# A change to a kernel

A Trainium2 kernel in raw Bass. Each change is traced through the code before it is run; then its result is given, and at the end why.

## The inputs

From the reference program:

~~~python
D_MODEL = 1024
BATCH = 1
SEQ = 512
DEPTH = 1
DEC_BATCH = 8
DEC_SEQ = 4
PAST_LEN = 4096
PAGE_SIZE = 128
RWKV_HEADS = 8
RWKV_HEAD_DIM = 64
RWKV_WIDTH = RWKV_HEADS * RWKV_HEAD_DIM
LORA_W = 64
LORA_A = 64
LORA_V = 32
LORA_G = 128
RWKV_SPLITS = (RWKV_WIDTH, 2 * RWKV_WIDTH, 3 * RWKV_WIDTH, 3 * RWKV_WIDTH + LORA_W, 3 * RWKV_WIDTH + LORA_W + LORA_A)
RWKV_COLS = 3 * RWKV_WIDTH + LORA_W + LORA_A + LORA_G
GN_EPS = RWKV_HEAD_DIM * 1e-5
CONV_WIDTH = 31
CONV_CH = 512
CONV_BUF = CONV_WIDTH - 1
N_MEM = 256
MEM_HEADS = 4
MEM_HEAD_DIM = 128
MEM_WIDTH = MEM_HEADS * MEM_HEAD_DIM
N_BRANCH = 3
OFF_GLU = RWKV_COLS
OFF_Q = OFF_GLU + 2 * CONV_CH
OFF_GATE = OFF_Q + MEM_WIDTH
IN_COLS = OFF_GATE + N_BRANCH * D_MODEL
N_EXPERTS = 128
TOP_K = 8
D_EXPERT = 256
D_SHARED = 256
ROUTED_SCALE = 2.5
MOE_BLOCK = 64
LN_EPS = 1e-5
ALPHA = (2 * DEPTH) ** 0.25
BETA = (8 * DEPTH) ** -0.25
kernel_name = 'rwkv7_conformer_memattn_moe_deepnorm_step'
~~~

The reference program's inputs, by name, type and shape:

~~~text
x_prompt: float32 [1, 512, 1024]
x_sample: float32 [8, 4, 1024]
state_wkv: float32 [1, 8, 8, 64, 64]
state_shift: float32 [1, 8, 1024]
state_conv: float32 [1, 8, 30, 512]
cache_mem_k: float32 [1, 8, 256, 4, 128]
cache_mem_v: float32 [1, 8, 256, 4, 128]
mem_prompt: float32 [1, 256, 1024]
w_in: float32 [1, 1024, 6400]
w_in_vmix: float32 [0, 1024, 32]
mu_shift: float32 [1, 1792]
mu_vmix: float32 [0, 32]
w0: float32 [1, 512]
w_up: float32 [1, 64, 512]
a0: float32 [1, 512]
a_up: float32 [1, 64, 512]
v0: float32 [0, 512]
v_up: float32 [0, 32, 512]
g_up: float32 [1, 128, 512]
k_k: float32 [1, 512]
k_a: float32 [1, 512]
r_k: float32 [1, 8, 64]
lnx_g: float32 [1, 512]
lnx_b: float32 [1, 512]
w_o_a: float32 [1, 512, 1024]
conv_w: float32 [1, 31, 512]
conv_b: float32 [1, 512]
cn_g: float32 [1, 512]
cn_b: float32 [1, 512]
w_o_b: float32 [1, 512, 1024]
w_mem_kv: float32 [1, 1024, 1024]
w_o_c: float32 [1, 512, 1024]
w_out: float32 [1, 1024, 1024]
ln1_g: float32 [1, 1024]
ln1_b: float32 [1, 1024]
ln2_g: float32 [1, 1024]
ln2_b: float32 [1, 1024]
w_router: float32 [1, 1024, 128]
b_router: float32 [1, 128]
w_e1: float32 [1, 128, 1024, 256]
w_e3: float32 [1, 128, 1024, 256]
w_e2: float32 [1, 128, 256, 1024]
w_s1: float32 [1, 1024, 256]
w_s3: float32 [1, 1024, 256]
w_s2: float32 [1, 256, 1024]
~~~

## The kernel

This version passes the check below. Parts that the changes do not touch are left out, as marked.

~~~python
from contextlib import ExitStack
import concourse.bass as bass
from concourse import mybir
F32 = mybir.dt.float32
U32 = mybir.dt.uint32
I32 = mybir.dt.int32
ALU = mybir.AluOpType
ACT = mybir.ActivationFunctionType
AX = mybir.AxisListType
ds = bass.ds
P = 128
D = 1024
KD = D // P
SEQ, BS, TS = 512, 8, 4
SB = TS + 1
NS = BS * SB
NT = SEQ + NS
HALF = NT // 2
W = 512
# ... lines 20 to 32 left out
NE, TOPK, DE = 128, 8, 256
# ... lines 34 to 38 left out
SLOTS = 64
FAR = 8192.0
TILES = [(i * P, P) for i in range(SEQ // P)] + [(SEQ, NS)]
NTT = len(TILES)
# ... lines 43 to 49 left out
ARENA = 50688
WEXP = 6 * 1024
# ... lines 52 to 63 left out
O_TOP = ARENA - 2 * WEXP
# ... lines 65 to 73 left out
        self.ident = self.sb("ident", [P, P])
# ... lines 75 to 81 left out
        self.slot = self.sb("slot", [P, 2 * SLOTS])
        self.half = self.sb("half", [P, 1])
# ... lines 84 to 89 left out
        self.index = self.sb("index", [P, 4, 2], U32)
        self.ps = [ctx.enter_context(nc.psum_tensor(f"bank{i}", [P, 512], F32)) for i in range(8)]
    def sb(self, name, shape, dt=F32):
        return self.ctx.enter_context(self.nc.sbuf_tensor(name, shape, dt))
    def sem(self, name):
        if name not in self.sems:
            self.sems[name] = self.nc.alloc_semaphore(name=name)
        return self.sems[name]
# ... lines 98 to 105 left out
    def at(self, offset, *shape):
        n = 1
        for s in shape:
            n *= s
        assert offset + n <= ARENA
        v = self.arena[:, offset:offset + n]
        if len(shape) == 2:
            return v.rearrange("p (a b) -> p a b", a=shape[0])
        if len(shape) == 3:
            return v.rearrange("p (a b c) -> p a b c", a=shape[0], b=shape[1])
        if len(shape) == 4:
            return v.rearrange("p (a b c d) -> p a b c d", a=shape[0], b=shape[1], c=shape[2])
        return v
def sample_cols(ap):
    return ap.rearrange("p (b s) -> p b s", s=SB)[:, :, 1:SB]
def stage_load(nc, m, io):
# ... lines 122 to 132 left out
    s_t, s_e = m.sem("turned"), m.sem("turned_copied")
# ... lines 134 to 145 left out
    with nc.Block() as block:
# ... lines 147 to 212 left out
        def _(pe):
            pe.wait_ge(s_const, 1)
            for g, (sem, val, n, sources, _) in enumerate(groups):
# ... lines 216 to 221 left out
                last.then_inc(s_t, 1)
        @block.vector
        def _(dve):
            for g, (_, _, n, sources, out) in enumerate(groups):
                dve.wait_ge(s_t, g + 1)
                src = m.ps[g % 8][:, 0:n * len(sources)]
                if len(out.shape) == 3:
                    src = src.rearrange("p (k n) -> p k n", n=n)
                if len(out.shape) == 4:
                    src = src.rearrange("p (k b i) -> p k b i", k=KW, b=BS // 2)
# ... lines 232 to 235 left out
                dve.tensor_copy(out, src).then_inc(s_e, 1)
            dve.wait_ge(s_e, len(groups))
            dve.memset(proj[:, :, 0:1], 0.0)
def stage_project(nc, m, io):
# ... lines 240 to 254 left out
    with nc.Block() as block:
        @block.sync
        def _(sp):
            def load(n, col):
                sp.dma_start(wbuf[:, n % 2], w_in[:, :, ds(col, P)]).then_inc(s_w[n % 2], 16)
            load(0, OFF_GLU)
            load(1, OFF_GLU + P)
            for t0, tn, col in ((2, N_GLU - 2, OFF_GLU + 2 * P), (T_RW, N_RW, 0), (T_Q, N_Q, OFF_Q)):
                with sp.Fori(0, tn // 2) as i:
                    for u in range(2):
                        sp.wait_ge(s_mm, 2 * i + t0 + u - 1)
                        sp.dma_start(wbuf[:, u], w_in[:, :, ds((2 * i + u) * P + col, P)]).then_inc(s_w[u], 16)
# ... lines 267 to 319 left out
        def _(act):
            act.sem_inc(s_free, 2)
            def copy_tiles(first, count, func):
                with act.Fori(0, count // 2) as i:
                    for u in range(2):
                        act.wait_ge(s_mm, 2 * i + first + u + 1)
# ... lines 326 to 328 left out
                        act.wait_ge(s_ev, 2 * i + first + u + 1)
                        act.sem_inc(s_free, 1)
# ... lines 331 to 335 left out
            act.activation(last_rows[0:BS * TS, 1, :], m.ps[5][0:BS * TS, :], ACT.Copy).then_inc(s_gc, 1)
            for g in range(4):
                act.wait_ge(m.sem("mem_turned"), g + 1)
                act.activation(memT[:, 4 * (g % 2):4 * (g % 2) + 4, (g // 2) * P:(g // 2 + 1) * P],
                               m.ps[g][:, :].rearrange("p (k n) -> p k n", k=4), ACT.Copy).then_inc(m.sem("memT_ready"), 1)
            for half in range(2):
                act.wait_ge(m.sem("mem_weights_used"), 2 * half + 2)
# ... lines 343 to 392 left out
def stage_prepare(nc, m, io):
# ... lines 394 to 397 left out
    up, down, before = m.at(O_UP, KW, SEQ), m.at(O_DOWN, KW, SEQ), m.at(O_BEFORE, KW, NT)
# ... lines 399 to 402 left out
    rows = m.at(O_TOP + KW * NT + KW * NS, 6, W)
    sem = m.sem
    s_w, s_in = sem("lora_weights"), sem("lora_inputs")
    s_mm, s_ev = sem("prepare_product"), sem("prepare_copied")
    halves = [(h * HALF, (h + 1) * HALF) for h in range(2)]
    with nc.Block() as block:
        @block.sync
        def _(sp):
# ... lines 411 to 414 left out
            for q in range(6):
                sp.dma_start(io["sample_vectors"][:, :, q, :].rearrange("h r i -> r h i"),
                             rows[0:NS, q, :].rearrange("r (h i) -> r h i", i=HD)).then_inc(sem("sample_vectors_out"), 16)
            sp.wait_ge(sem("sample_vectors_out"), 96)
        @block.tensor
        def _(pe):
# ... lines 421 to 426 left out
            pe.wait_ge(s_in, 1)
# ... lines 428 to 448 left out
        def _(act):
            act.activation(proj[0:64, T_WA, 1:PW], proj[0:64, T_WA, 1:PW], ACT.Tanh)
            act.activation(proj[:, T_G, 1:PW], proj[:, T_G, 1:PW], ACT.Sigmoid).then_inc(s_in, 1)
            g = 0
            for j in range(KW):
                for out, func, vec in ((rate, ACT.Sigmoid, V_W0), (agate, ACT.Sigmoid, V_A0), (outg, ACT.Copy, None)):
                    act.wait_ge(s_mm, g + 1)
                    for h, (a, b) in enumerate(halves):
                        src = m.ps[2 * (g % 4) + h][:, 0:HALF]
# ... lines 458 to 468 left out
            act.activation(decay_s, rate[:, :, SEQ:NT], ACT.Exp, scale=-1.0).then_inc(sem("sample_decay"), 1)
# ... lines 470 to 472 left out
            for q in range(6):
                act.wait_ge(sem("sample_rows"), q + 1)
                act.activation(rows[0:NS, q, :], m.ps[q][0:NS, :], ACT.Copy).then_inc(sem("sample_rows_copied"), 1)
        @block.vector
        def _(dve):
# ... lines 478 to 497 left out
            dve.sem_inc(sem("key_sums"), 1)
# ... lines 499 to 523 left out
def stage_wkv(nc, m, io):
# ... lines 525 to 528 left out
    up, down, before = m.at(O_UP, KW, SEQ), m.at(O_DOWN, KW, SEQ), m.at(O_BEFORE, KW, NT)
# ... lines 530 to 549 left out
    sem = m.sem
# ... lines 551 to 554 left out
    s_y, s_yd, s_yt, s_yc = sem("y_done"), sem("y_spread"), sem("y_turned"), sem("y_copied")
# ... lines 556 to 570 left out
    with nc.Block() as block:
# ... lines 572 to 583 left out
        def _(pool):
# ... lines 585 to 595 left out
            def sample_step(t):
# ... lines 597 to 599 left out
                for g in range(4):
                    rows = slice(8 * g, 8 * g + 8)
# ... lines 602 to 630 left out
        def _(pe):
            def chunk(n, u, more):
                pe.wait_ge(s_bd, n + 1)
                pe.wait_ge(s_v, n + 1)
                for p in range(KW):
# ... lines 636 to 642 left out
                    pe.transpose(b(p)[:, 320:448], bd_b[u][:, p, :], m.ident[:, :]).then_inc(s_gram, 1)
# ... lines 644 to 671 left out
                for p in range(KW):
                    pe.wait_ge(s_sac, 4 * n + p + 1)
                    pe.matmul(b(p)[:, 0:64], nr[:, p, 1, :], sa[:, p, :], start=False, stop=True).then_inc(s_y, 1)
# ... lines 675 to 686 left out
        def _(act):
# ... lines 688 to 692 left out
            def chunk(n, u, more):
                if more:
                    values(n + 1, 1 - u)
                for p in range(KW):
                    act.wait_ge(s_kr, 4 * n + p + 1)
                    act.activation(vb[:, p, :], b(p)[:, 256:448], ACT.Copy).then_inc(s_vb, 1)
# ... lines 699 to 703 left out
                for p in range(KW):
                    act.wait_ge(s_u, 4 * n + p + 1)
                    act.activation(rhs[:, p, :], a(p)[:, 0:64], ACT.Copy, scale=-1.0).then_inc(s_un, 1)
                for p in range(KW):
                    act.wait_ge(s_sa, 4 * n + p + 1)
                    act.activation(sa[:, p, :], a(p)[:, 64:128], ACT.Copy).then_inc(s_sac, 1)
                for p in range(KW):
                    act.wait_ge(s_y, 4 * n + p + 1)
                    act.activation(ydiag[0:HD, p, 0:HD], b(p)[0:HD, 0:64], ACT.Copy)
                    act.activation(ydiag[HD:P, p, HD:P], b(p)[HD:P, 0:64], ACT.Copy).then_inc(s_yd, 1)
                for p in range(KW):
                    act.wait_ge(s_yt, 4 * n + p + 1)
                    act.activation(yout[:, p, ds(n * CH, CH)], b(p)[:, 64:128], ACT.Copy).then_inc(s_yc, 1)
            act.sem_inc(s_yc, 4)
# ... lines 718 to 721 left out
            act.activation(sout[0:HD].rearrange("p a b -> p (a b)"), m.ps[0][0:HD, :], ACT.Copy).then_inc(sem("state_rows"), 1)
# ... lines 723 to 727 left out
        def _(dve):
# ... lines 729 to 737 left out
            def chunk(n, u, more):
                for p in range(KW):
# ... lines 740 to 744 left out
                    dve.tensor_tensor(rinv[:, p, :], m.ident[:], nr[:, p, 0, :], ALU.subtract).then_inc(s_mask, 1)
# ... lines 746 to 761 left out
            dve.sem_inc(s_sd, 4)
# ... lines 763 to 771 left out
def stage_attend(nc, m, io):
# ... lines 773 to 796 left out
    SCALE = float(P) ** -0.5
    sem = m.sem
    R32 = HD // 2
    with nc.Block() as block:
# ... lines 801 to 913 left out
        def _(act):
# ... lines 915 to 918 left out
            def key_cacheT(b):
                act.wait_ge(sem("key_cache_turned"), b + 1)
                for g in range(2):
                    act.activation(kcT[b % 2][:, 2 * g:2 * g + 2, :], m.ps[g][:, :].rearrange("p (k n) -> p k n", k=2),
                                   ACT.Copy).then_inc(sem("key_cacheT_ready"), 1)
            def sample_exp(b):
                act.wait_ge(sem("sample_maxima"), b + 1)
                act.activation(sprob[:, b, :], m.ps[7][:, (b % 2) * NM:(b % 2 + 1) * NM], ACT.Exp, bias=sneg[:, b:b + 1],
                               scale=SCALE, accum_out=ssum[:, b:b + 1]).then_inc(sem("sprob_raw"), 1)
            for h in range(MH):
                key_cacheT(2 * h)
                act.wait_ge(sem("maxima"), h + 1)
                for i in range(4):
                    last = act.activation(probs[:, i, :], m.ps[2 + i // 2][:, (i % 2) * NM:(i % 2 + 1) * NM], ACT.Exp,
                                          bias=stats[:, i:i + 1], scale=SCALE, accum_out=stats[:, 8 + i:9 + i])
# ... lines 934 to 937 left out
                for t in range(MT):
                    act.activation(probsT[:, t, :], m.ps[4 + t][:, :], ACT.Copy).then_inc(sem("probsT_ready"), 1)
                act.wait_ge(sem("att_done"), h + 1)
                act.activation(att[:, h, 0:SEQ], m.ps[6][:, :], ACT.Copy).then_inc(sem("att_copied"), 1)
                sample_exp(2 * h + 1)
            for g in range(2):
                act.wait_ge(sem("sprob_turned"), g + 1)
                act.activation(sprobT[:, 2 * g:2 * g + 2].rearrange("p b t n -> p (b t n)"), m.ps[2 + g][:, :], ACT.Copy)\
                   .then_inc(sem("sprobT_ready"), 1)
            for g in range(2):
                act.wait_ge(sem("sample_att"), g + 1)
                act.activation(srows[:, 4 * g:4 * g + 4, :].rearrange("p b d -> p (b d)"), m.ps[g][:, :], ACT.Copy)\
                   .then_inc(sem("sample_att_copied"), 1)
            act.wait_ge(sem("att_zeroed"), 1)
            for g in range(2):
                act.wait_ge(sem("sample_att_turned"), g + 1)
                at = SEQ + 4 * SB * g
                for h in range(MH):
                    act.activation(sample_cols(att[:, h, at:at + 4 * SB]),
                                   m.ps[6 + g][:, :].rearrange("p (b c) -> p b c", b=4)[:, :, (h + 1) * WIN - TS:(h + 1) * WIN],
                                   ACT.Copy)
# ... lines 959 to 1003 left out
                                       m.ps[0][:, j * 32:(j + 1) * 32].rearrange("p (b t) -> p b t", b=BS))
O_GW = O_PROJ + T_K * PW
O_OW = O_GW + 2 * D
O_GATE = O_OW + 2 * W
O_GTMP = O_GATE + 2 * NT
# ... lines 1009 to 1020 stand in the diff
    bonus, outg = m.at(O_AGATE, KW, NT), m.at(O_OUTG, KW, NT)
    order = ((2, "w_o_c", m.at(O_ATT, KW, NT)), (1, "w_o_b", conv), (0, "w_o_a", yv))
    gw = [m.at(O_GW + u * D, KD, P) for u in range(2)]
    ow = [m.at(O_OW + u * W, KW, P) for u in range(2)]
    gate, gtmp = m.at(O_GATE, 2, NT), m.at(O_GTMP, NT)
# ... lines 1026 to 1029 left out
    wout, ws = m.at(O_WOUT, KD, D), m.at(O_WS, 2, KD, DE)
    w_in = io["w_in"][0].rearrange("(k p) n -> p k n", p=P)
    sem = m.sem
# ... lines 1033 to 1036 left out
    with nc.Block() as block:
        @block.sync
        def _(sp):
            def load(x, u, tile):
                b, name, _ = order[x]
                w_o = io[name][0].rearrange("(k p) n -> p k n", p=P)
                sp.dma_start(gw[u], w_in[:, :, ds(tile * P + OFF_GATE + b * D, P)]).then_inc(sem(f"branch_weights_{u}"), 16)
                sp.dma_start(ow[u], w_o[:, :, ds(tile * P, P)]).then_inc(sem(f"branch_weights_{u}"), 16)
            for x in range(3):
                if x == 0:
                    load(0, 0, 0)
                    load(0, 1, 1)
# ... lines 1049 to 1052 left out
                if x == 2:
                    for y, name in enumerate(("w_s1", "w_s3")):
                        sp.dma_start(ws[:, y], io[name][0].rearrange("(k p) n -> p k n", p=P)).then_inc(sem("shared_loaded"), 16)
                with sp.Fori(1 if x == 0 else 0, I) as i:
                    for u in range(2):
                        sp.wait_ge(s_o, 8 * x + 2 * i + u - 1)
                        load(x, u, 2 * i + u)
        @block.tensor
        def _(pe):
# ... lines 1062 to 1074 left out
            def head_sums(src):
                for j in range(KW):
                    for h in range(2):
                        mm = pe.matmul(m.ps[2 * j + h][:, 0:HALF], m.heads[:, :], src[:, j, h * HALF:(h + 1) * HALF],
                                       start=True, stop=True)
                mm.then_inc(s_ns, 1)
            def channel_sums(src):
                for h in range(2):
                    for j in range(KW):
                        mm = pe.matmul(m.ps[h][:, 0:HALF], m.ones[:, :], src[:, j, h * HALF:(h + 1) * HALF],
# ... lines 1085 to 1108 left out
        def _(act):
# ... lines 1110 to 1139 left out
            for j in range(KW):
                last = act.activation(conv[:, j, :], conv[:, j, :], ACT.Silu, scale=m.vec[:, V_CG + j:V_CG + j + 1],
                                      bias=m.vec[:, V_CBB + j:V_CBB + j + 1])
            last.then_inc(sem("conv_ready"), 1)
            for x in (1, 2):
                with act.Fori(0, I) as i:
# ... lines 1146 to 1148 left out
        def _(dve):
            def step(x, i, u):
                s = 8 * x + 2 * i + u
                dst = merged[:, ds(2 * i + u, 1), :].rearrange("p a n -> p (a n)")
                dve.wait_ge(s_sig, s + 1)
                dve.wait_ge(s_o, s + 1)
                for h in range(2):
                    cols = slice(h * HALF, (h + 1) * HALF)
# ... lines 1157 to 1160 left out
                dve.sem_inc(s_free, 1)
# ... lines 1162 to 1164 left out
            dve.sem_inc(s_free, 2)
# ... lines 1166 to 1185 left out
            with dve.Fori(0, I) as i:
                for u in range(2):
                    step(1, i, u)
                    y, dev = yv[:, ds(i, 1), :], ysq[:, ds(i, 1), :]
# ... lines 1190 to 1194 left out
                    else:
                        dve.tensor_scalar(y, y, m.vec[:, ds(i + V_LG, 1)], m.vec[:, ds(i + V_LB, 1)], ALU.mult, ALU.add)
                        dve.drain()
                        dve.tensor_tensor(y, y, bonus[:, ds(i, 1), :], ALU.add)
                        dve.drain()
                        dve.tensor_tensor(y, y, outg[:, ds(i, 1), :], ALU.mult)
                        dve.drain()
            dve.sem_inc(sem("rwkv_ready"), 1)
            with dve.Fori(0, I) as i:
                for u in range(2):
                    step(2, i, u)
O_WOUT = O_TOP
O_WS = O_WOUT + KD * D
assert O_WS + 2 * KD * DE <= ARENA
# ... lines 1209 to 1211 left out
assert O_LNP + 2 * D <= O_RATE
O_JUNK = O_RATE
O_W2S = O_RATE + D
O_WR = O_W2S + 2 * D
O_BR = O_WR + D
O_MSTAT = O_BR + NE
assert O_MSTAT + 64 <= O_MERGED
O_HT = O_MERGED + KD * NT
# ... lines 1220 to 1227 stand in the diff
O_ROUTE = (O_MERGED + 4 * NT, O_JUNK, O_WR)
assert O_SCORE >= 2 * WEXP and O_XMORE[2] + D <= O_MERGED and O_XMORE[1] + D <= O_TOP
assert O_ROUTE[0] + 3 * NTT * NE + 8 * NTT + 32 <= O_MERGED + KD * NT and O_WEXP[3] + WEXP <= O_ROWS
ABSENT = 4096.0
MAX_ROUNDS = (BS * TS + SEQ + SLOTS - 1) // SLOTS
def stage_mix(nc, m, io):
# ... lines 1234 to 1236 left out
    ws = m.at(O_WS, 2, KD, DE)
    sact = m.at(O_MERGED, 2, NT)
    ssil = m.at(O_MERGED + 2 * NT, 2, NT)
    stats, score = m.at(O_MSTAT, NTT, 8), m.at(O_SCORE, NTT, NE)
    xin = [xr[:, 0, :], xr[:, 1, :], *(m.at(o, D) for o in O_XMORE)]
    place, info, bias = m.at(O_PLACE, NTT, NEP), m.at(O_INFO, NTT, NEP, 3), m.at(O_BR, NE)
# ... lines 1243 to 1246 left out
    sem = m.sem
    s_z, s_mean, s_sq = sem("z_product"), sem("z_mean"), sem("z_squares")
    s_var, s_dev, s_h, s_zf = sem("z_variance"), sem("z_deviation"), sem("h_rows_ready"), sem("z_banks_read")
    s_ht, s_hc, s_rt, s_rc = sem("h_turned"), sem("h_turned_copied"), sem("router_done"), sem("router_copied")
    with nc.Block() as block:
        @block.sync
        def _(sp):
            sp.dma_start(wr, io["w_router"][0].rearrange("(k p) n -> p k n", p=P)).then_inc(sem("router_loaded"), 16)
            sp.dma_start(w2s, io["w_s2"][0].rearrange("(k p) n -> p k n", p=P)).then_inc(sem("shared_loaded"), 16)
# ... lines 1256 to 1268 stand in the diff
            sp.wait_ge(sem("residual_out"), 16 * NTT)
            sp.wait_ge(sem("h_rows_out_0"), 48)
            sp.wait_ge(sem("h_rows_out_1"), 32)
        @block.gpsimd
        def _(pool):
            pool.memset(score[:, NTT - 1, :], 1.0).then_inc(sem("score_zeroed"), 1)
            for x, name in enumerate(("ln1_g", "ln1_b")):
                pool.dma_start(lnp[:, x, :], io[name][0:1, :].to_broadcast([P, D]))\
                    .then_inc(sem("ln1_loaded"), 16)
            for i, (c0, n) in enumerate(TILES[:-1]):
# ... lines 1279 to 1282 left out
            for i, (c0, n) in enumerate(TILES):
# ... lines 1284 to 1286 left out
        def _(pe):
# ... lines 1288 to 1296 left out
            def turn(i):
                c0, n = TILES[i]
                pe.wait_ge(s_h, i + 1)
                if i >= 1:
                    pe.wait_ge(s_hc, i)
                for k in range(KD):
                    mm = pe.transpose(m.ps[4 + k // 4][:, (k % 4) * n:(k % 4 + 1) * n], z[0:n, i % 2, k * P:(k + 1) * P],
                                      m.ident[0:n, 0:n])
                mm.then_inc(s_ht, 1)
            def route(i):
                c0, n = TILES[i]
                pe.wait_ge(s_hc, i + 1)
# ... lines 1309 to 1316 left out
            for i in range(NTT):
                if i + 1 < NTT:
                    product(i + 1)
                turn(i)
# ... lines 1321 to 1339 left out
            for i, (c0, n) in enumerate(TILES):
# ... lines 1341 to 1348 left out
        def _(act):
            def copy_turned(i):
                c0, n = TILES[i]
                act.wait_ge(s_ht, i + 1)
                for g in range(2):
                    last = act.activation(hT[:, 4 * g:4 * g + 4, c0:c0 + n],
                                          m.ps[4 + g][:, 0:4 * n].rearrange("p (k n) -> p k n", k=4), ACT.Copy)
                last.then_inc(s_hc, 1)
                act.wait_ge(s_rt, i + 1)
                act.activation(score[0:n, i, :], m.ps[6][0:n, 0:NE], ACT.Copy).then_inc(s_rc, 1)
# ... lines 1359 to 1376 left out
        def _(dve):
            dve.wait_ge(sem("ln1_loaded"), 32)
            for i, (c0, n) in enumerate(TILES):
# ... lines 1380 to 1382 left out
                if i >= 2:
                    dve.wait_ge(sem(f"h_rows_out_{i % 2}"), 16 * (i // 2))
                    dve.wait_ge(s_ht, i - 1)
                    dve.wait_ge(sem("h_kept"), i - 1)
                for h in range(2):
                    cols = slice(h * 512, (h + 1) * 512)
# ... lines 1389 to 1430 left out
            den, scale = small[:, 0:NTT], small[:, 8:8 + NTT]
# ... lines 1432 to 1435 left out
            dve.reciprocal(scale, den)
            dve.drain()
            rows8 = small[:, 16:16 + NTT]
            dve.tensor_scalar(rows8, m.row[:, :], float(TOPK), -1.0 - FAR, ALU.mult, ALU.add)
            dve.memset(info[:, :, NE:NEP, :], 0.0)
            dve.memset(place[:, :, NE:NEP], ABSENT)
            dve.drain()
            for i in range(NTT):
                dve.tensor_scalar(info[:, i, 0:NE, 0], m.ones[:, :], m.row[:, i:i + 1], -FAR, ALU.mult, ALU.add)
                dve.tensor_scalar(info[:, i, 0:NE, 1], rank[:, i, :], rows8[:, i:i + 1], None, ALU.add)
                dve.tensor_scalar(info[:, i, 0:NE, 2], gated[:, i, :], scale[:, i:i + 1], None, ALU.mult)
# ... lines 1447 to 1449 left out
            dve.tensor_tensor(place[:, 0:4, 0:NE], m.ps[4][:, :].rearrange("p (a n) -> p a n", a=4), rest[:, 0:4, :], ALU.add)
            dve.tensor_tensor(place[:, 4, 0:NE], m.ps[5][:, 0:NE], rest[:, 4, :], ALU.add)
# ... lines 1452 to 1454 left out
            dve.tensor_scalar(top8[:, 0, 0:MAX_ROUNDS - 1], m.slot[:, 1:MAX_ROUNDS], float(SLOTS), most, ALU.mult, ALU.is_lt)
# ... lines 1456 to 1458 left out
            dve.tensor_scalar(m.rounds[:, :], more, 1.0, None, ALU.add)
            for i, (c0, n) in enumerate(TILES):
                if i == 0:
                    dve.wait_ge(sem("h_kept"), NTT)
                dve.wait_ge(sem("shared_rows"), i + 1)
                for h in range(2):
# ... lines 1465 to 1499 stand in the diff
        @block.sync
        def _(sp):
# ... lines 1502 to 1645 stand in the diff
O_RES = O_PART[-1] + TOPK * D
O_CSTAT = O_RES + NTT * D
ORDER = (0, 1, 2, 4, 3)
assert 3 * TOPK * D <= O_LN2 and O_CSTAT + 8 * NTT <= ARENA
def stage_combine(nc, m, io):
    part, z = [m.at(o, TOPK, D) for o in O_PART], m.at(O_RES, NTT, D)
    lnp, stats = m.at(O_LN2, 2, D), m.at(O_CSTAT, NTT, 8)
    sem = m.sem
    s_sum, s_sq, s_var, s_dev, s_y = (sem(f"final_{x}") for x in ("sum", "squares", "variance", "deviation", "rows"))
    with nc.Block() as block:
        @block.sync
        def _(sp):
            routed = io["routed_rows"].rearrange("(t k) d -> t k d", k=TOPK)
            for i in ORDER:
                c0, n = TILES[i]
                if i < NTT - 1:
                    for k in range(0, TOPK, 4):
# ... lines 1663 to 1669 left out
            for at, i in enumerate(ORDER):
                c0, n = TILES[i]
                sp.wait_ge(s_y, at + 1)
# ... lines 1673 to 1679 left out
        def _(pool):
            pool.memset(part[NTT - 1][0:NS, :, :], 0.0).then_inc(sem("rows_cleared"), 1)
            for i in ORDER:
                n = TILES[i][1]
                rows = part[i][0:n, 4:8, :].rearrange("p k d -> p (k d)")
                pool.wait_ge(sem(f"parts_loaded_{i}"), 16 * (3 if i < NTT - 1 else 1 + TS))
                pool.drain()
                pool.tensor_tensor(rows[:, 0:2 * D], rows[:, 0:2 * D], rows[:, 2 * D:4 * D], ALU.add)
                pool.drain()
                pool.tensor_tensor(rows[:, 0:D], rows[:, 0:D], rows[:, D:2 * D], ALU.add).then_inc(sem("high_ranks_summed"), 1)
        @block.scalar
        def _(act):
            for at, i in enumerate(ORDER):
# ... lines 1693 to 1697 left out
                act.activation(st[:, 4:5], st[:, 2:3], ACT.Sqrt, scale=1.0 / D, bias=m.eps[0:n, 1:2]).then_inc(s_dev, 1)
                act.wait_ge(s_var, at + 1)
                act.activation(zi, zi, ACT.Identity, scale=st[:, 5:6], bias=st[:, 6:7]).then_inc(sem("final_normed"), 1)
        @block.vector
        def _(dve):
            def total(at, i, n):
                zi, st, rows = z[0:n, i, :], stats[0:n, i, :], part[i][0:n, :, :].rearrange("p k d -> p (k d)")
                dve.wait_ge(sem(f"parts_loaded_{i}"), 16 * (3 if i < NTT - 1 else 1 + TS))
                for width in (2 * D, D):
                    dve.tensor_tensor(rows[:, 0:width], rows[:, 0:width], rows[:, width:2 * width], ALU.add)
                    dve.drain()
                dve.tensor_tensor(zi, zi, rows[:, 0:D], ALU.add)
                dve.wait_ge(sem("high_ranks_summed"), at + 1)
                dve.drain()
                dve.scalar_tensor_tensor(out=zi, in0=zi, scalar=1.0, in1=rows[:, 4 * D:5 * D], op0=ALU.mult, op1=ALU.add,
# ... lines 1713 to 1715 left out
            def scale(at, i, n):
# ... lines 1717 to 1721 left out
            def affine(at, i, n):
# ... lines 1723 to 1728 left out
                dve.tensor_tensor(zi, zi, lnp[0:n, 1, :], ALU.add).then_inc(s_y, 1)
            for at, i in enumerate(ORDER):
# ... lines 1731 to 1733 left out
                scale(at, i, TILES[i][1])
# ... lines 1735 to 1737 left out
SHAPES = {
# ... lines 1739 to 1745 left out
    "w_router": (1, D, NE), "b_router": (1, NE), "w_e1": (1, NE, D, DE), "w_e3": (1, NE, D, DE),
    "w_e2": (1, NE, DE, D), "w_s1": (1, D, DE), "w_s3": (1, D, DE), "w_s2": (1, DE, D),
# ... lines 1748 to 1753 left out
def build(nc):
    io = {n: nc.dram_tensor(f"in_{n}", s, F32, kind="ExternalInput").ap() for n, s in SHAPES.items()}
    io |= {n: nc.dram_tensor(n, s, F32, kind="ExternalOutput").ap() for n, s in OUTPUTS}
    io["sample_vectors"] = nc.dram_tensor("sample_vectors", (8, NS, 6, HD), F32, kind="Internal").ap()
    io["sample_y"] = nc.dram_tensor("sample_y", (2, 8, BS, TS, HD // 2), F32, kind="Internal").ap()
# ... lines 1759 to 1765 stand in the diff
            stage(nc, m, io)
            if stage is stage_wkv:
                m.recycle(WKV_ONLY)
def kernel(**inputs):
    import numpy as np
# ... lines 1771 to 1777 left out
~~~

## The check

Each version is built for the chip and then run in the instruction-level simulator with its race detector on. The run must end, and the outputs must be finite and agree with the reference within bounds. A version can fail by a data race, a semaphore race, a deadlock, NaN or inf, wrong values, a read of memory that it has not written, or a refusal by the build. The simulator fills memory that was never written with NaN and refuses most reads of bytes that still belong to an earlier tile.

## Change 1, to the kernel above

~~~diff
--- before.py
+++ after.py
@@ -1009,12 +1009,18 @@
 assert O_GTMP + NT <= O_PROJ + (T_Q + N_Q) * PW
 O_MERGED = O_KKEY
 assert O_MERGED + KD * NT <= O_EXT
-def prefetch_expert(sp, m, io, e, buf, at, sem):
-    w = m.at(at, 3, 2 * D)
-    for x, name in enumerate(("w_e1", "w_e3", "w_e2")):
-        c = KD if x < 2 else 2
-        src = io[name][0][ds(e, 1)].rearrange("e (p c) n -> p (e c n)", c=c)
-        sp.dma_start(w[:, x, :], src).then_inc(sem(f"expert_weights_{buf}"), 16)
+def load_w13(sp, m, io, e, buf, sem):
+    w = m.at(O_WEXP[buf], 3, 2 * D)
+    for x, name in enumerate(("w_e1", "w_e3")):
+        src = io[name][0][ds(e, 1)].rearrange("e (p c) n -> p (e c n)", c=KD)
+        sp.dma_start(w[:, x, :], src).then_inc(sem, 16)
+def load_w2(sp, m, io, e, buf, sem):
+    w = m.at(O_WEXP[buf], 3, 2 * D)
+    src = io["w_e2"][0][ds(e, 1)].rearrange("e (p c) n -> p (e c n)", c=2)
+    sp.dma_start(w[:, 2, :], src).then_inc(sem, 16)
+def prefetch_expert(sp, m, io, e):
+    load_w13(sp, m, io, e, e, m.sem(f"expert_w13_{e // 2}"))
+    load_w2(sp, m, io, e, e, m.sem(f"expert_w2_{e // 2}"))
 def stage_merge(nc, m, io):
     xT, proj = m.at(O_XT, KD, NT), m.at(O_PROJ, N_PROJ, PW)
     yv, conv = proj[:, T_R:T_R + KW, 1:PW], m.at(O_CONV, KW, NT)
@@ -1220,8 +1226,8 @@
 assert O_HT + KD * NT <= O_TOP
 O_SCORE = O_MSTAT + 64
 O_WEXP = (O_TOP, O_TOP + WEXP, 0, WEXP)
-AHEAD = 3
-NEP = NE + AHEAD
+AHEAD = 2
+NEP = NE + 2 * AHEAD
 O_PLACE = O_SCORE + NTT * NE
 O_INFO = O_HT + KD * NT
 O_XMORE = (O_INFO + NTT * NEP * 3, O_INFO + NTT * NEP * 3 + D, O_PLACE + NTT * NEP)
@@ -1256,13 +1262,13 @@
             sp.dma_start(bias, io["b_router"][0:1, :].to_broadcast([P, NE])).then_inc(sem("router_bias_loaded"), 16)
             sp.wait_ge(sem("x_again_1"), 16)
             for e in (2, 3):
-                prefetch_expert(sp, m, io, e, e, O_WEXP[e], sem)
+                prefetch_expert(sp, m, io, e)
             for i, (c0, n) in enumerate(TILES):
                 sp.wait_ge(s_h, i + 1)
                 sp.dma_start(io["h_rows"][c0:c0 + n, :], z[0:n, i % 2, :]).then_inc(sem(f"h_rows_out_{i % 2}"), 16)
-            prefetch_expert(sp, m, io, 0, 0, O_WEXP[0], sem)
+            prefetch_expert(sp, m, io, 0)
             sp.wait_ge(sem("shared_hidden"), 4)
-            prefetch_expert(sp, m, io, 1, 1, O_WEXP[1], sem)
+            prefetch_expert(sp, m, io, 1)
             for i, (c0, n) in enumerate(TILES):
                 sp.wait_ge(sem("shared_rows_added"), i + 1)
                 sp.dma_start(io["residual"][c0:c0 + n, :], xin[i][0:n, :]).then_inc(sem("residual_out"), 16)
@@ -1465,35 +1471,40 @@
                     cols = slice(h * 512, (h + 1) * 512)
                     last = dve.tensor_tensor(xin[i][0:n, cols], xin[i][0:n, cols], m.ps[2 * (i % 2) + h][0:n, :], ALU.add)
                 last.then_inc(sem("shared_rows_added"), 1)
+NP = NE // 2
 O_XG = 2 * WEXP
-assert O_XG + 4 * D <= O_SCORE
+assert O_XG + 2 * D <= O_SCORE
 O_LN2 = 24 * 1024
 assert O_PLACE + NTT * NEP <= O_LN2 and O_LN2 + 2 * D <= O_TOP
 O_XTE = O_LN2 + 2 * D
-O_YG = O_XTE + 2 * KD * SLOTS
-O_OH = O_YG + D
-O_HE = O_OH + 2 * NTT * 2 * SLOTS
-O_SE = O_HE + 2 * 2 * SLOTS
-O_SI = O_SE + 2 * 2 * SLOTS
-assert O_SI + 4 * 3 <= O_INFO and O_INFO + NTT * NEP * 3 <= O_TOP
+O_YG = O_XTE + 2 * KD * P
+O_OH = O_YG + 2 * D
+O_HE = O_OH + 2 * NTT * P
+O_SE = O_HE + DE
+O_HTE = O_SE + DE
+O_GATES = O_HTE + DE
+assert O_GATES + 4 <= O_INFO and O_INFO + NTT * NEP * 3 <= O_TOP
 def stage_experts(nc, m, io):
     place, info = m.at(O_PLACE, NTT, NEP), m.at(O_INFO, NTT, NEP, 3)
-    xg, yg = m.at(O_XG, 4, D), m.at(O_YG, 2, D // 2)
-    xt, onehot = m.at(O_XTE, 2, KD, SLOTS), m.at(O_OH, 2, NTT, 2 * SLOTS)
-    hid, sil, slots = m.at(O_HE, 2, 2, SLOTS), m.at(O_SE, 2, 2 * SLOTS), m.at(O_SI, 4, 3)
+    xg, yg = m.at(O_XG, 2, D), m.at(O_YG, 2, D)
+    xt, onehot = m.at(O_XTE, 2, KD, P), m.at(O_OH, 2, NTT, 2, SLOTS)
+    hid, sil, hidT, gates = m.at(O_HE, DE), m.at(O_SE, DE), m.at(O_HTE, 2, P), m.at(O_GATES, 4)
     weights = [m.at(o, 3, 2 * D) for o in O_WEXP]
-    w1 = [w[:, 0, :].rearrange("p (c n) -> p c n", c=KD) for w in weights]
-    w3 = [w[:, 1, :].rearrange("p (c n) -> p c n", c=KD) for w in weights]
+    w13 = [w[:, 0:2, :].rearrange("p x (c n) -> p x c n", c=KD) for w in weights]
     w2 = [w[:, 2, :].rearrange("p (c n) -> p c n", c=2) for w in weights]
     sem = m.sem
     s_oh, s_slot, s_idx = sem("one_hot_ready"), sem("slots_found"), sem("slot_indices_ready")
-    s_in = [sem(f"rows_gathered_{u}") for u in range(4)]
-    gathers = [(NEP - u + 3) // 4 for u in range(4)]
-    s_out = [sem(f"rows_scattered_{u}") for u in range(2)]
-    s_t, s_xt = sem("expert_rows_turned"), sem("expert_rows_copied")
-    s_gu, s_sil, s_hid, s_y = sem("expert_products"), sem("expert_silu"), sem("expert_hidden"), sem("expert_output")
+    s_in = [sem(f"rows_gathered_{v}") for v in range(2)]
+    s_out = [sem(f"rows_scattered_{v}") for v in range(2)]
+    s_t, s_xt = sem("pair_rows_turned"), sem("pair_rows_copied")
+    s_gu, s_sil, s_hid = sem("pair_products"), sem("pair_silu"), sem("pair_hidden")
+    s_ht, s_hc, s_y = sem("hidden_turned"), sem("hidden_copied"), sem("pair_output")
     s_yv, s_ya = sem("output_scaled_vector"), sem("output_scaled_scalar")
+    s_w13 = [sem(f"expert_w13_{v}") for v in range(2)]
+    s_w2 = [sem(f"expert_w2_{v}") for v in range(2)]
+    NQ = NP + AHEAD
     S = SLOTS
+    p_slot, p_turn, p_gu, p_ht, p_y = m.ps[0], m.ps[1:3], m.ps[3], m.ps[4], m.ps[5:7]
     def rounds(eng):
         return eng.value_load(m.rounds[0:1, 0:1], min_val=1, max_val=MAX_ROUNDS)
     with nc.Block() as block:
@@ -1502,144 +1513,151 @@
             count = rounds(sp)
             for x, name in enumerate(("ln2_g", "ln2_b")):
                 sp.dma_start(m.at(O_LN2, 2, D)[:, x, :], io[name][0:1, :].to_broadcast([P, D])).then_inc(sem("ln2_loaded"), 16)
-            def load(r, first, u, e):
-                sp.wait_ge(s_y, NE * r + first + u + 1)
-                prefetch_expert(sp, m, io, e, u, O_WEXP[u], sem)
+            def load(r, done, v, e):
+                sp.wait_ge(s_gu, NP * r + done + 1)
+                for t in range(2):
+                    load_w13(sp, m, io, e + t, 2 * v + t, s_w13[v])
+                sp.wait_ge(s_y, NP * r + done + 1)
+                for t in range(2):
+                    load_w2(sp, m, io, e + t, 2 * v + t, s_w2[v])
             with sp.Fori(0, count) as r:
-                with sp.Fori(0, NE // 4 - 1) as i:
-                    for u in range(4):
-                        load(r, 4 * i, u, 4 * i + 4 + u)
+                with sp.Fori(0, NP // 2 - 1) as i:
+                    for v in range(2):
+                        load(r, 2 * i + v, v, 4 * i + 4 + 2 * v)
                 with sp.If(r < count - 1):
-                    for u in range(4):
-                        load(r, NE - 4, u, u)
+                    for v in range(2):
+                        load(r, NP - 2 + v, v, 2 * v)
         @block.gpsimd
         def _(pool):
             count = rounds(pool)
-            for u in range(4):
-                pool.dma_start(xg[0:S, u, :], io["h_rows"][0:S, :]).then_inc(s_out[u % 2], 16)
-            for u in range(2):
-                pool.wait_ge(s_out[u], 32)
-            def gather(r, n, u):
-                pool.wait_ge(s_idx, NEP * r + n + 2)
-                pool.sem_inc(sem("gathers_begun"), 1)
-                pool.indirect_dma_start(xg[0:S, u, :], None, io["h_rows"][:, :],
-                                        bass.IndirectOffsetOnAxis(ap=m.index[0:S, u, 0:1], axis=0),
-                                        bounds_check=NT - 1, oob_is_err=False).then_inc(s_in[u], 16)
+            pool.memset(xg, 0.0)
+            pool.drain()
+            for v in range(2):
+                pool.sem_inc(s_out[v], 32)
+            def gather(r, n, v, w):
+                pool.wait_ge(s_idx, NQ * r + n + 1)
+                pool.wait_ge(s_t, (NP + 1) * r + n - 1)
+                pool.indirect_dma_start(xg[:, v, :], None, io["h_rows"][:, :],
+                                        bass.IndirectOffsetOnAxis(ap=m.index[:, w, 0:1], axis=0),
+                                        bounds_check=NT - 1, oob_is_err=False).then_inc(s_in[v], 16)
+            pool.sem_inc(s_t, 2)
             with pool.Fori(0, count) as r:
                 for n in range(AHEAD):
-                    gather(r, n, n)
-                with pool.Fori(0, NE // 4) as i:
+                    gather(r, n + 2, n, n)
+                with pool.Fori(0, NP // 4) as i:
                     for u in range(4):
                         n = 4 * i + u
-                        gather(r, n + AHEAD, (u + AHEAD) % 4)
-                        pool.wait_ge(s_yv, NE * r + n + 3)
-                        pool.wait_ge(s_ya, NE * r + n + 3)
-                        pool.sem_inc(sem("scatters_begun"), 1)
-                        pool.indirect_dma_start(io["routed_halves"][:, :],
+                        gather(r, n + AHEAD + 2, u % 2, (u + AHEAD) % 4)
+                        pool.wait_ge(s_yv, NP * r + n + 2)
+                        pool.wait_ge(s_ya, NP * r + n + 2)
+                        pool.indirect_dma_start(io["routed_rows"][:, :],
                                                 bass.IndirectOffsetOnAxis(ap=m.index[:, u, 1:2], axis=0),
                                                 yg[:, u % 2, :], None,
-                                                bounds_check=2 * NT * TOPK - 1, oob_is_err=False).then_inc(s_out[u % 2], 16)
+                                                bounds_check=NT * TOPK - 1, oob_is_err=False).then_inc(s_out[u % 2], 16)
         @block.tensor
         def _(pe):
             count = rounds(pe)
-            def find_slots(r, n, u):
-                pe.wait_ge(s_oh, NEP * r + n + 1)
-                pe.wait_ge(s_idx, NEP * r + n + 1)
+            def find_slots(r, n, v):
+                pe.wait_ge(s_oh, NQ * r + n + 1)
+                pe.wait_ge(s_idx, NQ * r + n + 2)
                 for i in range(NTT):
-                    mm = pe.matmul(m.ps[0][:, 0:3], onehot[:, u % 2, i, :],
-                                   info[:, i, ds(n, 1), :], start=(i == 0), stop=(i == NTT - 1))
+                    mm = pe.matmul(p_slot[:, 0:6], onehot[:, v, i].rearrange("p e s -> p (e s)"),
+                                   info[:, i, ds(2 * n, 2), :].rearrange("p e x -> p (e x)"), start=(i == 0), stop=(i == NTT - 1))
                 mm.then_inc(s_slot, 1)
-            def turn(u):
+            def turn(v):
                 for c in range(KD):
-                    mm = pe.transpose(m.ps[1][:, c * S:(c + 1) * S], xg[0:S, u % 4, c::KD], m.ident[0:S, 0:S])
+                    mm = pe.transpose(p_turn[c // 4][:, (c % 4) * P:(c % 4 + 1) * P], xg[:, v, c::KD], m.ident[:, :])
                 mm.then_inc(s_t, 1)
             with pe.Fori(0, count) as r:
-                find_slots(r, 0, 0)
-                find_slots(r, 1, 1)
-                pe.wait_ge(s_in[0], 16 * gathers[0] * r + 16)
-                pe.wait_ge(s_xt, (NE + 1) * r + 1)
-                find_slots(r, 2, 2)
+                for n in range(AHEAD):
+                    find_slots(r, n, n)
+                pe.wait_ge(s_in[0], 16 * (NQ // 2) * r + 16)
+                pe.wait_ge(s_xt, (NP + 1) * r + 1)
                 turn(0)
-                with pe.Fori(0, NE // 4) as i:
-                    for u in range(4):
-                        n = 4 * i + u
-                        prod = m.ps[2 + u % 2]
-                        pe.wait_ge(sem(f"expert_weights_{u}"), (48 * NE // 4) * r + 48 * i + 48)
-                        pe.wait_ge(s_xt, (NE + 1) * r + n + 2)
-                        for x, w in enumerate((w1[u], w3[u])):
-                            for j in range(2):
-                                q = 2 * x + j
-                                for c in range(KD):
-                                    mm = pe.matmul(prod[:, q * S:(q + 1) * S], w[:, c, j::2], xt[:, u % 2, c, :],
-                                                   start=(c == 0), stop=(c == KD - 1))
+                with pe.Fori(0, NP // 2) as i:
+                    for v in range(2):
+                        n = 2 * i + v
+                        pe.wait_ge(s_w13[v], (64 * NP // 2) * r + 64 * i + 64)
+                        pe.wait_ge(s_xt, (NP + 1) * r + n + 2)
+                        for c in range(KD):
+                            for t in range(2):
+                                mm = pe.matmul(p_gu[t * S:(t + 1) * S, :], xt[:, v, c, t * S:(t + 1) * S],
+                                               w13[2 * v + t][:, :, c, :], start=(c == 0), stop=(c == KD - 1))
                         mm.then_inc(s_gu, 1)
-                        pe.wait_ge(s_in[(u + 1) % 4], 16 * gathers[(u + 1) % 4] * r + 16 * i + 16 * ((u + 1) // 4) + 16)
-                        find_slots(r, n + AHEAD, u + AHEAD)
-                        turn(u + 1)
-                        pe.wait_ge(s_hid, NE * r + n + 1)
-                        pe.wait_ge(s_yv, NE * r + n + 1)
-                        pe.wait_ge(s_ya, NE * r + n + 1)
+                        pe.wait_ge(s_in[1 - v], 16 * (NQ // 2) * r + 16 * i + 16 * v + 16)
+                        turn(1 - v)
+                        pe.wait_ge(s_hid, NP * r + n + 1)
+                        for j in range(2):
+                            mm = pe.transpose(p_ht[:, j * P:(j + 1) * P], hid[:, j::2], m.ident[:, :])
+                        mm.then_inc(s_ht, 1)
+                        find_slots(r, n + AHEAD, v)
+                        pe.wait_ge(s_w2[v], (32 * NP // 2) * r + 32 * i + 32)
+                        pe.wait_ge(s_hc, NP * r + n + 1)
+                        pe.wait_ge(s_yv, NP * r + n + 1)
+                        pe.wait_ge(s_ya, NP * r + n + 1)
                         for j in range(2):
                             for h in range(2):
-                                mm = pe.matmul(m.ps[4 + 2 * (u % 2) + h][h * S:(h + 1) * S, :], hid[:, u % 2, j, :],
-                                               w2[u][:, j, h * 512:(h + 1) * 512], start=(j == 0), stop=(j == 1))
+                                for t in range(2):
+                                    mm = pe.matmul(p_y[h][t * S:(t + 1) * S, :], hidT[:, j, t * S:(t + 1) * S],
+                                                   w2[2 * v + t][:, j, h * 512:(h + 1) * 512], start=(j == 0), stop=(j == 1))
                         mm.then_inc(s_y, 1)
         @block.scalar
         def _(act):
             count = rounds(act)
-            act.sem_inc(s_ya, 2)
+            act.sem_inc(s_ya, 1)
             act.sem_inc(s_xt, 1)
-            def copy_turned(r, n, u):
-                act.wait_ge(s_t, (NE + 1) * r + n + 1)
-                act.activation(xt[:, u % 2, :, :], m.ps[1][:, :].rearrange("p (c s) -> p c s", c=KD), ACT.Copy)\
-                   .then_inc(s_xt, 1)
+            def copy_turned(r, n, v):
+                act.wait_ge(s_t, (NP + 1) * r + n + 3)
+                for g in range(2):
+                    last = act.activation(xt[:, v, 4 * g:4 * g + 4, :], p_turn[g][:, :].rearrange("p (c s) -> p c s", c=4), ACT.Copy)
+                last.then_inc(s_xt, 1)
             with act.Fori(0, count) as r:
                 copy_turned(r, 0, 0)
-                with act.Fori(0, NE // 4) as i:
+                with act.Fori(0, NP // 4) as i:
                     for u in range(4):
                         n = 4 * i + u
-                        act.wait_ge(s_gu, NE * r + n + 1)
-                        act.activation(sil[:, u % 2, :], m.ps[2 + u % 2][:, 0:2 * S], ACT.Silu).then_inc(s_sil, 1)
-                        copy_turned(r, n + 1, u + 1)
-                        act.wait_ge(s_y, NE * r + n + 1)
-                        act.wait_ge(s_out[u % 2], (16 * NE // 2) * r + 32 * i + 16 * (u // 2) + 32)
-                        act.activation(yg[S:P, u % 2, :], m.ps[5 + 2 * (u % 2)][S:P, :], ACT.Copy,
-                                       scale=slots[S:P, u, 2:3]).then_inc(s_ya, 1)
+                        act.wait_ge(s_gu, NP * r + n + 1)
+                        act.activation(sil, p_gu[:, 0:DE], ACT.Silu).then_inc(s_sil, 1)
+                        copy_turned(r, n + 1, 1 - u % 2)
+                        act.wait_ge(s_y, NP * r + n + 1)
+                        act.wait_ge(s_out[u % 2], (16 * NP // 2) * r + 32 * i + 16 * (u // 2) + 32)
+                        act.activation(yg[:, u % 2, 512:D], p_y[1][:, :], ACT.Copy, scale=gates[:, u:u + 1]).then_inc(s_ya, 1)
         @block.vector
         def _(dve):
             count = rounds(dve)
-            dve.sem_inc(s_yv, 2)
+            dve.sem_inc(s_yv, 1)
             dve.sem_inc(s_idx, 1)
-            def one_hot(n, u):
-                for i in range(NTT):
-                    last = dve.tensor_scalar(onehot[:, u % 2, i, :], m.slot[:, :], place[:, i, ds(n, 1)], None, ALU.is_equal)
-                last.then_inc(s_oh, 1)
-            def slots_out(r, n, u):
-                dve.wait_ge(s_slot, NEP * r + n + 1)
-                dve.tensor_copy(slots[:, u, :], m.ps[0][:, 0:3])
-                dve.tensor_scalar(m.index[0:S, u, 0:1], m.ps[0][0:S, 0:1], FAR, None, ALU.add).then_inc(s_idx, 1)
+            slot5 = m.slot[:, 0:S].rearrange("p (a e s) -> p a e s", a=1, e=1).to_broadcast([P, NTT, 2, S])
+            def one_hot(n, v):
+                at = place[:, :, ds(2 * n, 2)].rearrange("p a (e o) -> p a e o", o=1).to_broadcast([P, NTT, 2, S])
+                dve.tensor_tensor(onehot[:, v], slot5, at, ALU.is_equal).then_inc(s_oh, 1)
+            def slots_out(r, n, w):
+                dve.wait_ge(s_slot, NQ * r + n + 1)
+                for t in range(2):
+                    rows = slice(t * S, (t + 1) * S)
+                    dve.tensor_copy(gates[rows, w:w + 1], p_slot[rows, 3 * t + 2:3 * t + 3])
+                    last = dve.tensor_scalar(m.index[rows, w, :], p_slot[rows, 3 * t:3 * t + 2], FAR, None, ALU.add)
+                last.then_inc(s_idx, 1)
             with dve.Fori(0, count) as r:
                 for n in range(AHEAD):
                     one_hot(n, n)
                     slots_out(r, n, n)
-                with dve.Fori(0, NE // 4) as i:
+                with dve.Fori(0, NP // 4) as i:
                     for u in range(4):
                         n = 4 * i + u
-                        one_hot(n + AHEAD, u + AHEAD)
-                        dve.wait_ge(s_sil, NE * r + n + 1)
-                        dve.tensor_tensor(hid[:, u % 2, :, :].rearrange("p j s -> p (j s)"), m.ps[2 + u % 2][:, 2 * S:4 * S],
-                                          sil[:, u % 2, :], ALU.mult).then_inc(s_hid, 1)
-                        dve.wait_ge(s_ya, NE * r + n + 2)
+                        one_hot(n + AHEAD, u % 2)
+                        dve.wait_ge(s_sil, NP * r + n + 1)
+                        dve.tensor_tensor(hid, p_gu[:, DE:2 * DE], sil, ALU.mult).then_inc(s_hid, 1)
+                        dve.wait_ge(s_ht, NP * r + n + 1)
+                        dve.tensor_copy(hidT.rearrange("p j s -> p (j s)"), p_ht[:, 0:2 * P]).then_inc(s_hc, 1)
+                        dve.wait_ge(s_out[u % 2], (16 * NP // 2) * r + 32 * i + 16 * (u // 2) + 32)
                         slots_out(r, n + AHEAD, (u + AHEAD) % 4)
-                        dve.wait_ge(s_out[u % 2], (16 * NE // 2) * r + 32 * i + 16 * (u // 2) + 32)
-                        dve.tensor_scalar(m.index[:, u, 1:2], slots[:, u, 1:2], 2.0, m.half[:, 0:1], ALU.mult, ALU.add)
-                        dve.wait_ge(s_y, NE * r + n + 1)
-                        dve.tensor_scalar(yg[0:S, u % 2, :], m.ps[4 + 2 * (u % 2)][0:S, :], slots[0:S, u, 2:3], None, ALU.mult)\
+                        dve.wait_ge(s_y, NP * r + n + 1)
+                        dve.tensor_scalar(yg[:, u % 2, 0:512], p_y[0][:, :], gates[:, u:u + 1], None, ALU.mult)\
                            .then_inc(s_yv, 1)
-                for u in range(2):
-                    dve.wait_ge(s_out[u], (16 * NE // 2) * r + 16 * NE // 2 + 32)
-                for u in range(4):
-                    dve.wait_ge(s_in[u], 16 * gathers[u] * r + 16 * gathers[u])
+                for v in range(2):
+                    dve.wait_ge(s_out[v], (16 * NP // 2) * r + 16 * NP // 2 + 32)
+                    dve.wait_ge(s_in[v], 16 * (NQ // 2) * r + 16 * (NQ // 2))
                 dve.tensor_scalar(place, place, -float(S), None, ALU.add)
                 dve.drain()
 O_PART = [i * TOPK * D for i in range(3)] + [O_LN2 + 2 * D + i * TOPK * D for i in range(2)]
@@ -1759,7 +1777,6 @@
     io["h_rows"] = nc.dram_tensor("h_rows", (NT, D), F32, kind="Internal").ap()
     io["residual"] = nc.dram_tensor("residual", (NT, D), F32, kind="Internal").ap()
     io["routed_rows"] = nc.dram_tensor("routed_rows", (NT * TOPK, D), F32, kind="Internal").ap()
-    io["routed_halves"] = io["routed_rows"].rearrange("r (h d) -> (r h) d", h=2)
     with ExitStack() as ctx:
         m = Memory(nc, ctx)
         for stage in STAGES:
~~~

### Trace

1. Hunks in order.
- `prefetch_expert` splits into `load_w13` and `load_w2`; semaphores become `expert_w13_{0,1}` and `expert_w2_{0,1}`, one per pair buffer.
- `AHEAD` 3 to 2, `NEP` 131 to 132; this sizes `place` and `info`.
- Stage mix calls `prefetch_expert` with the new signature for experts 2, 3, 0, 1.
- Arena: `xg` has two slots, `yg` holds full rows, and `xt`, `onehot`, `hid`, `sil`, `hidT`, `gates` are laid out anew.
- PSUM: bank 0 slots, 1-2 turns, 3 products, 4 hidden turn, 5-6 output.
- All five engine bodies of `stage_experts` are rewritten for pairs; `s_idx`, `s_t`, `s_out`, `s_yv`, `s_ya` get new counts.
- `routed_halves` is dropped.

2. Prefetch counts. Experts 2 and 3 give `expert_w13_1` two DMAs each, 4 x 16 = 64, and `expert_w2_1` 32; experts 0 and 1 give the `_0` semaphores the same. PE waits 64 at i=0 for w13 and 32 for w2, the full totals, so a partial completion cannot satisfy them. At i=1 the waits are 128 and 64, which `load` supplies after `s_gu` or `s_y` reaches `done + 1`. For v=0, done=0, the w13 buffers are rewritten only after pair 0's products. The last trip is i=31, and the loads inside a round run 31 trips, for pairs 2 to 63. These agree.

3. Space. `O_XTE` = 24576 + 2048 = 26624; `O_YG` = 28672; `O_OH` = 30720; `O_HE` = 30720 + 1280 = 32000; `O_SE` = 32256; `O_HTE` = 32512; `O_GATES` = 32768, ending at 32772. `O_TOP` = 50688 - 12288 = 38400. `O_INFO` rests on `O_KKEY`, whose line is left out, so the first assert's margin cannot be formed here. `xg` ends at 12288 + 2048 = 14336, less than the 16384 that the old assert already demanded below `O_SCORE`.

4. Operands. The slot product has K=128, M=128 and N=6. `p_gu[t*64:(t+1)*64, :]` is 512 fp32, one bank, starting at partition 0 or 64, which are allowed column positions. `p_turn` takes four 128-column transposes per bank. `hid[:, j::2]` is 128 columns. In `hid`'s multiply one input is PSUM and the other SBUF, within the rule of one PSUM tensor input. Nothing illegal appears in these.

5. First trip over the slot semaphores. Vector starts with `dve.sem_inc(s_idx, 1)`, so `s_idx` = 1. Then `one_hot(0, 0)` raises `s_oh` to 1. Then `slots_out(0, 0, 0)` executes `dve.wait_ge(s_slot, NQ * r + n + 1)`, that is `s_slot >= 1`. Only after that can `last.then_inc(s_idx, 1)` bring `s_idx` to 2.

6. PE in the same trip runs `find_slots(0, 0, 0)`: `pe.wait_ge(s_oh, 1)` passes; then `pe.wait_ge(s_idx, NQ * r + n + 2)` asks for `s_idx >= 2`. `s_slot` is raised only by `mm.then_inc(s_slot, 1)` after that wait. Question: does anything else raise `s_idx` to 2? In the new block the increments are the one `sem_inc` of 1 and the one in `slots_out`. Pool's `sem_inc` calls touch `s_out` and `s_t`; Scalar's touch `s_ya` and `s_xt`.

7. Could an earlier stage leave `slot_indices_ready` at 1? The removed code tests that. It had the same `sem_inc(s_idx, 1)` and PE waited for `NEP * r + n + 1`. With an initial 1, `find_slots(n)` waits until the n-th `slots_out` has read bank 0, exactly the protection that a single slot bank needs. A leftover 1 would have let the old gather's `n + 2` pass one pair early. So the passing version's count fits a start of exactly 1, and no printed line adds another.

8. The other reader of the same semaphore. Pool's first gather is `gather(r, 0 + 2, 0, 0)`, waiting for `s_idx >= 3`. With a start of 1, `slots_out` for pair 0 gives 2 and for pair 1 gives 3. A start of 2 would give 3 right after pair 0. Both the PE and Pool thresholds therefore sit one above what the single `sem_inc` supplies. In a middle trip, `find_slots(r=0, n=10)` needs 12, while slots 0..9 done gives 1 + 10 = 11, so the shortfall is not peculiar to the first trip. At n=65, the last, 67 is needed and 66 is available.

9. Is the PE wait escaped on any path? `rounds` has `min_val=1`, so the `Fori(0, count)` body runs at least once and `find_slots(0, 0, 0)` is its first work. PE has nothing before it that helps Vector, and Vector has nothing between `one_hot` and the `s_slot` wait. The cycle is PE on `s_idx` 2, Vector on `s_slot` 1.

10. What runs before the stop. Pool clears `xg`, executes `drain`, raises `s_out` by 32 and `s_t` by 2, and waits at the gather. Scalar raises `s_ya` and `s_xt`, then waits for `s_t >= 3`, which needs a PE transpose. SP writes `O_LN2` with two DMAs, 24576 to 26624, which no new buffer of the block overlaps, then waits for `s_gu >= 1`. `one_hot(0, 0)` reads `place` and `m.slot` from earlier stages and writes only `onehot`. None of these accesses meet.

11. Remaining counts, briefly. `s_t` with 2 from Pool: `copy_turned(0)` waits for 3, the first turn. The gather for pair 2 carries argument 4 and waits for `s_t >= 3`, so slot 0 of `xg` has been turned. `s_in` receives 33 gathers per buffer and round, matching `NQ // 2`. `s_yv` starting at 1 matches PE's `n + 1`, and the scatter waits `n + 2`. These hang together; only `s_idx` is out of step.

12. Weighing. The `s_idx` cycle lies at the first instruction pair of the round, on every schedule, before any gather, product or scatter. The unformed space total is a possible build refusal that the printed lines do not support. The forecast is a stop with PE, Vector, Pool, Scalar and SP all waiting in `stage_experts`.

Verdict before the run: it deadlocks (chance of passing: 2 in 100).

### Result

The version deadlocked.

~~~text
DeadlockException: Deadlock detected!
simulate(): machine quiescent with 32 timeline(s) still parked — deadlock:
  core 0 I-6363: parked on SemWait { wait: SyncWait { sync_type: semaphore, id: 250, ant_name: Some("slot_indices_ready"), wait_mode: sem_ge_reg, wait_value: None, wait_reg: Some("PE_tmp_6360") }, receive_overhead_ns: 29 }
  core 0 I-6655: parked on SemWait { wait: SyncWait { sync_type: semaphore, id: 255, ant_name: Some("pair_rows_turned"), wait_mode: sem_ge_reg, wait_value: None, wait_reg: Some("Activation_tmp_6652") }, receive_overhead_ns: 8 }
  core 0 I-6776: parked on SemWait { wait: SyncWait { sync_type: semaphore, id: 249, ant_name: Some("slots_found"), wait_mode: sem_ge_reg, wait_value: None, wait_reg: Some("DVE_tmp_6773") }, receive_overhead_ns: 7 }
[cut]
~~~

## Trying a fix

Steps 5, 6 and 8 found it: PE is parked on `slot_indices_ready` and DVE on `slots_found`, Activation behind them on `pair_rows_turned`; the rest is cut. `dve.sem_inc(s_idx, 1)` must supply two, because the PE and Pool thresholds share that offset; lowering PE's alone would leave Pool short.

~~~diff
--- before.py
+++ after.py
@@ -1627,5 +1627,5 @@
             count = rounds(dve)
             dve.sem_inc(s_yv, 1)
-            dve.sem_inc(s_idx, 1)
+            dve.sem_inc(s_idx, 2)
             slot5 = m.slot[:, 0:S].rearrange("p (a e s) -> p a e s", a=1, e=1).to_broadcast([P, NTT, 2, S])
             def one_hot(n, v):
~~~

From 2, `find_slots` of pair n passes once pair n-1 has left bank 0, and the gather's n + 3 is reached exactly by `slots_out` of pair n. A round adds 66, which equals `NQ`, so later rounds keep the offset. No space total moves. The remaining risk is a fault in the pair pipeline that the early stop hid; the printed counts and buffer reuses agree, so a pass is expected. Chance of passing: 88 in 100.

The patched version stopped with an error in the simulator.

~~~text
RuntimeError: Attempt to update semaphore #253 rows_scattered_0 in software dma but it must start at 0 and instead its value is 32
~~~

### A second try, on top of the first

The first fault is gone: the run passed both parked waits and then stopped on another fault that the deadlock hid. The message says that `rows_scattered_0` must start at 0 for a software DMA but holds 32. The 32 comes from `pool.sem_inc(s_out[v], 32)`, and the update is the first Pool scatter into buffer 0. The version before the change reached the same 32 by Pool DMAs of 16 each. The change replaced them by a memset and a plain increment. A repair can supply 32 by Pool DMAs, or lower three waits by 32. DMAs mend it in one place, leave the waits as they are and give `xg` finite rows as the memset did; `rows_scattered_1` has the same slip. No printed line increments `s_in`, the other Pool DMA semaphore here, by `sem_inc`.

~~~diff
--- before.py
+++ after.py
@@ -1531,8 +1531,9 @@
         def _(pool):
             count = rounds(pool)
-            pool.memset(xg, 0.0)
-            pool.drain()
             for v in range(2):
-                pool.sem_inc(s_out[v], 32)
+                for t in range(2):
+                    pool.dma_start(xg[t * S:(t + 1) * S, v, :], io["h_rows"][t * S:(t + 1) * S, :]).then_inc(s_out[v], 16)
+            for v in range(2):
+                pool.wait_ge(s_out[v], 32)
             def gather(r, n, v, w):
                 pool.wait_ge(s_idx, NQ * r + n + 1)
~~~

Each `s_out` now starts at 0 and reaches 32 through two Pool DMAs, which fill disjoint halves of one `xg` slot, so no write meets another. Pool waits for 32 before any gather, and all 128 rows hold finite values. The later waits of 32 plus 16 per scatter stand unchanged. A later fault in values or ordering may still be hidden, but the traced counts agree. Chance of passing: 87 in 100.

The patched version passed the check.

The pass confirms the start of 2 for `s_idx` and a `s_out` raised to 32 by DMAs; only the simulator ran it, not a chip. The patch cures both faults. It gives up the change's local clear of `xg` for four DMAs from `h_rows`, and Pool waits for them. The first forecast's "so a pass is expected" was too hopeful: the next run stopped at the scatter semaphore. What the second try calls a "scatter into buffer 0" reads buffer 0 of `yg` and writes `routed_rows`. Lowering the PE and Pool thresholds by one each would be another place, so the first try's "must supply two" is too strict.

## Why change 1 failed

The rule comes from the code: a start of 1 plus the slot results 0 to n-1 gives n + 1, and the kernel before the change asked for that in `pe.wait_ge(s_idx, NEP * r + n + 1)`. Where the old threshold already asks for every increment that can be reached before the wait, as PE's does here, a threshold raised by one needs one more increment ahead of it, such as a start raised by one, or has to come down again. Lowering PE's alone would move the stop to pair 1: its gather, called with 3, waits for 4, which needs slot result 2, while PE waits for `s_in[1]` before `find_slots` of pair 2. On change 1 a chip would hang as well, because nothing else raises the semaphore; this follows from the code (not run on one).

The second fault has its own rule, which the Trainium skill's page "DMA: Bandwidth & Descriptors" gives for any DMA semaphore and the message for a software DMA: the semaphore of a software DMA must be 0 at its first such use. Before the change, starting DMAs on Pool kept to it.

The trace in hindsight. The forecast was right. Steps 5 and 6 decided it. The figures of step 8 hold: 12 against 11, and 67 against 66. Its Pool threshold indeed sits one above what a start of 1 and the slot results up to that pair give, though the trace did not follow it to the second cycle at pair 1.

Step 11's "only `s_idx` is out of step" is too wide. Step 10 names Pool's raise of `s_out` by 32, but no step asks whether a semaphore that Pool's DMAs update may start there; the run after the first patch refused it. Step 7's "one pair early" is a slip, since the old gather counts single experts. Step 3's open doubt about the space is settled, since the run reached the simulator, and step 7's about an earlier increment by PE's stop at its first slot wait. The patched version passed with the other counts of step 11 unchanged.

To carry over. When a change shifts the added constant in a wait or the pipeline depth, recount for the first trip the initial increment plus the increments already reachable against every waiter of that semaphore, on each engine. Where a change raises a semaphore by a plain increment, ask whether a Pool DMA (a software DMA) updates that semaphore later: it has to be 0 at the first such update.
